# A change to a kernel

A Trainium2 kernel in raw Bass. Each change is traced through the code before it is run; then its result is given, and at the end why.

## The inputs

From the reference program:

~~~python
D_MODEL = 1024
BATCH = 1
SEQ = 1024
DEPTH = 1
MLA_HEADS = 8
MLA_NOPE = 64
MLA_ROPE = 32
MLA_V = 64
MLA_Q_RANK = 256
MLA_KV_RANK = 128
ROPE_THETA = 10000.0
DIFF_HEADS = 4
DIFF_HEAD_DIM = 64
DIFF_V = 2 * DIFF_HEAD_DIM
T5_BUCKETS = 32
T5_MAX_DIST = 128
N_EXPERTS = 32
TOP_K = 4
D_EXPERT = 1024
SWIGLU_LIMIT = 7.0
SWIGLU_ALPHA = 1.702
Q_BLOCK = 128
EXPERT_BLOCK = 128
NORM_EPS = 1e-5
NEG_INF = -1e30
OFF_KV = MLA_Q_RANK
OFF_DQ = OFF_KV + MLA_KV_RANK + MLA_ROPE
OFF_DK = OFF_DQ + DIFF_HEADS * 2 * DIFF_HEAD_DIM
OFF_DV = OFF_DK + DIFF_HEADS * 2 * DIFF_HEAD_DIM
OFF_GATE = OFF_DV + DIFF_HEADS * DIFF_V
IN_TOTAL = OFF_GATE + 2 * D_MODEL
IN_SPLITS = (OFF_KV, OFF_DQ, OFF_DK, OFF_DV, OFF_GATE)
kernel_name = "hybrid_mla_diffattn_t5_moe"
_drawn_inputs = setup_inputs
def setup_inputs(seed: int = 0) -> dict:
    key = jax.random.key(seed)
    ks = jax.random.split(key, 24)
    f32 = jnp.float32
    def nrm(k, shape, scale):
        return jax.random.normal(k, shape, f32) * scale
    mla_q_out = MLA_HEADS * (MLA_NOPE + MLA_ROPE)
    mla_kv_out = MLA_HEADS * (MLA_NOPE + MLA_V)
    x = jax.random.normal(ks[0], (BATCH, SEQ, D_MODEL), f32)
    offset = jax.random.randint(ks[1], (BATCH, 1), 0, 4096, dtype=jnp.int32)
    positions = (offset + jnp.arange(SEQ, dtype=jnp.int32)[None, :]).astype(jnp.int32)
    return {
        "x": x,
        "positions": positions,
        "norm_mix": 1.0 + nrm(ks[2], (DEPTH, D_MODEL), 0.02),
        "w_in": nrm(ks[3], (DEPTH, D_MODEL, IN_TOTAL), D_MODEL ** -0.5),
        "mla_q_norm": 1.0 + nrm(ks[4], (DEPTH, MLA_Q_RANK), 0.02),
        "w_q_b": nrm(ks[5], (DEPTH, MLA_Q_RANK, mla_q_out), MLA_Q_RANK ** -0.5),
        "mla_kv_norm": 1.0 + nrm(ks[6], (DEPTH, MLA_KV_RANK), 0.02),
        "w_kv_b": nrm(ks[7], (DEPTH, MLA_KV_RANK, mla_kv_out), MLA_KV_RANK ** -0.5),
        "diff_lambda": nrm(ks[8], (DEPTH, 4, DIFF_HEAD_DIM), 0.1),
        "diff_subln": 1.0 + nrm(ks[9], (DEPTH, DIFF_V), 0.02),
        "rel_bias": nrm(ks[10], (T5_BUCKETS, DIFF_HEADS), 0.5),
        "w_up_mla": nrm(ks[11], (DEPTH, MLA_HEADS * MLA_V, D_MODEL), (MLA_HEADS * MLA_V) ** -0.5),
        "w_up_diff": nrm(ks[12], (DEPTH, DIFF_HEADS * DIFF_V, D_MODEL), (DIFF_HEADS * DIFF_V) ** -0.5),
        "w_out": nrm(ks[13], (DEPTH, D_MODEL, D_MODEL), D_MODEL ** -0.5),
        "norm_ffn": 1.0 + nrm(ks[14], (DEPTH, D_MODEL), 0.02),
        "w_router": nrm(ks[15], (DEPTH, D_MODEL, N_EXPERTS), D_MODEL ** -0.5),
        "b_router": nrm(ks[16], (DEPTH, N_EXPERTS), 0.01),
        "w1": nrm(ks[17], (DEPTH, N_EXPERTS, D_MODEL, 2 * D_EXPERT), D_MODEL ** -0.5),
        "b1": nrm(ks[18], (DEPTH, N_EXPERTS, 2 * D_EXPERT), 0.02),
        "w2": nrm(ks[19], (DEPTH, N_EXPERTS, D_EXPERT, D_MODEL), D_EXPERT ** -0.5),
        "b2": nrm(ks[20], (DEPTH, N_EXPERTS, D_MODEL), 0.02),
        "norm_final": 1.0 + nrm(ks[21], (D_MODEL,), 0.02),
    }
def setup_inputs(seed=0):
    import zlib
    import numpy as np
    out = dict(_drawn_inputs(seed))
    spreads = {}
    factors = {'mla_q_norm': 4.626,
     'mla_kv_norm': 4.683,
     'b1': 16.43,
     'b2': 18.856,
     'norm_final': 20.755,
     'diff_subln': 16.491,
     'b_router': 3.928,
     'norm_ffn': 4.101}
    for name, (base, spread) in spreads.items():
        noise = np.random.default_rng([zlib.crc32(name.encode()), seed]).standard_normal(out[name].shape)
        drawn = base * np.exp(spread * noise) if base else spread * noise
        out[name] = __import__('jax').numpy.asarray(drawn.astype(out[name].dtype))
    for name, factor in factors.items():
        out[name] = (out[name] * factor).astype(out[name].dtype)
    return out
~~~

## The kernel

This version passes the check below. Parts that the changes do not touch are left out, as marked.

~~~python
from contextlib import ExitStack
import numpy as np
import concourse.bass as bass
from concourse import mybir
F32 = mybir.dt.float32
I32 = mybir.dt.int32
U32 = mybir.dt.uint32
ALU = mybir.AluOpType
ACT = mybir.ActivationFunctionType
AX = mybir.AxisListType.X
P = 128
SEQ = 1024
D = 1024
KT = D // P
TT = SEQ // P
HALF = 512
EPS = 1e-5
NEG = -1e30
MLA_HEADS, NOPE, ROPE, MLA_V = 8, 64, 32, 64
# ... lines 20 to 36 left out
JH = JOB // P
# ... lines 38 to 76 left out
def rope_rows():
    half = np.arange(0, ROPE, 2, dtype=np.float32) / np.float32(ROPE)
    f = np.tile(np.power(np.float32(10000.0), -half), 2 * P // ROPE)
# ... lines 80 to 95 left out
class Since:
    def __init__(self, sem, count):
        self.sem, self.count = sem, count
class Chain:
    def __init__(self, eng, sem, base=0):
        self.eng, self.sem, self.n = eng, sem, base
# ... lines 102 to 117 left out
    g.sem = lambda name: ctx.enter_context(nc.semaphore(name))
# ... lines 119 to 122 left out
    g.before = g.sb("before", [P, P])
# ... lines 124 to 159 left out
def bank(g, b, n=1):
    return g.banks[:, b * HALF:(b + n) * HALF]
DV_EARLY = 3
def stage_front(g, io):
# ... lines 164 to 174 left out
    projected, lat_out, lat_sq, lat_sum, lat_root, lat_done = (
        g.sem(n) for n in ("projected", "lat_out", "lat_sq", "lat_sum", "lat_root", "lat_done"))
    row_made, row_out, row_moved, row_flipped, bias_made, bias_masked = (
        g.sem(n) for n in ("row_made", "row_out", "row_moved", "row_flipped", "bias_made", "bias_masked"))
    g.row_made, g.row_out = row_made, row_out
    g.lat_sq, g.lat_out = lat_sq, lat_out
    value_made, value_out, angles, trig, steps = (
        g.sem(n) for n in ("value_made", "value_out", "angles", "trig", "latent_steps"))
# ... lines 183 to 200 left out
    with nc.Block() as block:
        @block.sync
        def _(sp):
# ... lines 204 to 207 left out
            half = ROPE // 2
            for to, col, n in ((0, OFF_KR, ROPE), (ROPE, OFF_KR + half, half), (ROPE + half, OFF_KR, half)):
# ... lines 210 to 332 left out
        def _(dve):
# ... lines 334 to 364 left out
            def argument(quarter, out):
                chain.step(nc.vector.tensor_scalar(turns_i, angle, 1.0 / turn, quarter, ALU.mult, ALU.add))
                chain.step(nc.vector.tensor_copy(turns, turns_i))
                src = angle
                for part in (part1, part2, part3):
                    chain.step(nc.vector.scalar_tensor_tensor(out=out, in0=turns, scalar=-float(part), in1=src, op0=ALU.mult, op1=ALU.add))
                    src = out
                chain.step(nc.vector.tensor_scalar(out, out, quarter * turn, limit, ALU.add, ALU.min))
# ... lines 373 to 375 left out
            for m in range(3):
# ... lines 377 to 381 left out
                if m == 1:
                    argument(0.25, arg_cos)
                    dve.sem_inc(angles, 1)
# ... lines 385 to 398 left out
            chain.step(nc.vector.tensor_tensor(kr, kr, rot, ALU.add))
# ... lines 400 to 435 left out
def move_pair_biases(g, io, pool):
# ... lines 437 to 441 left out
    with pool.Fori(0, TT) as i:
        for n in range(1 + DIFF_HEADS):
            pool.wait_ge(g.general_steps, GENERAL_STEPS * i + (3 + 2 + n * (1 + 2 * (BUCKETS - 1))))
            pool.sem_inc(g.carried, 1)
            pool.dma_start(io.pair_bias[n, bass.ds(i * P, P), :], v.acc if n else v.mask).then_inc(g.general_dma, 16)
            pool.wait_ge(g.general_dma, GENERAL_OUT * i + (GENERAL_IN + 16 * (n + 1)))
            pool.sem_inc(g.carried, 1)
def make_pair_biases(g, dve):
# ... lines 450 to 456 left out
    with dve.Fori(0, TT) as i:
# ... lines 458 to 461 left out
        for h in range(DIFF_HEADS):
            chain.step(nc.vector.tensor_scalar(v.acc, v.mask, v.rel[:, h:h + 1], None, ALU.add))
            for b, least in enumerate(thresholds()):
                col = b * DIFF_HEADS + h
                chain.step(nc.vector.tensor_scalar(v.tmp, v.dist, float(least), v.delta[:, col:col + 1], ALU.is_ge, ALU.mult))
                chain.step(nc.vector.tensor_tensor(v.acc, v.acc, v.tmp, ALU.add))
            dve.wait_ge(g.general_dma, GENERAL_OUT * i + (GENERAL_IN + 16 * (h + 2)))
PAIR_DMAS = 9
def load_pair(g, io, sp, hp):
# ... lines 471 to 473 left out
    half = ROPE // 2
    for k in range(2):
        for to, step, col, n in ((0, NOPE, 0, NOPE), (2 * NOPE, ROPE, NOPE, ROPE),
                                 (2 * NOPE + 2 * ROPE, ROPE, NOPE + half, half),
                                 (2 * NOPE + 2 * ROPE + half, ROPE, NOPE, half)):
# ... lines 479 to 486 left out
def side_plan():
    units = [(kind, 0, half) for kind, half in PAIR_UNITS]
    fill, done, ready, tile = [[] for u in range(MLA_STEPS)], [[] for u in range(MLA_STEPS)], [len(units)], DV_EARLY
    for p in range(MLA_HEADS // 2):
        base, spread = 2 * TT * p, ((0, 3), (1, 3), (2, 2)),
        for first in (0, 3) if p == MLA_HEADS // 2 - 1 else (0,):
            k = 0
            for r, count in spread:
                fill[base + first + r] = [(len(units), k + n) for n in range(count)]
                k += count
# ... lines 497 to 499 left out
        if p + 1 < MLA_HEADS // 2:
            for r, (kind, half) in enumerate(PAIR_UNITS):
                fill[base + TT + r] = [(len(units), n) for n in range(1 if kind == KEYS else 2)]
                done[base + TT + r].append(len(units))
                units.append((kind, p + 1, half))
            ready.append(len(units))
    return units, fill, done, ready
def stage_mla(g, io):
# ... lines 508 to 510 left out
        g.sem(n) for n in ("side_made", "side_taken", "q_rotated", "rot_steps"))
# ... lines 512 to 528 left out
    rotated = lambda n: sum(kind == ROTATE for kind, p, half in units[:n])
    unit_bank = lambda n: bank(g, (2, 3, 0, 1, 4, 5)[n] if n < len(PAIR_UNITS) else 7)
    with nc.Block() as block:
# ... lines 532 to 539 left out
        def _(pool):
            def bring_masks(general):
# ... lines 542 to 545 left out
                with pool.Fori(0, MLA_HEADS // 2) as hp:
                    for u in range(UNITS):
                        pool.wait_ge(scored, UNITS * hp + (u + 1))
                        pool.sem_inc(g.carried, 1)
                        pool.dma_start(mask[:, u % 2, :], io.pair_bias[0, (u % TT) * P:(u % TT + 1) * P, :]).then_inc(g.general_dma, 16)
                        pool.wait_ge(g.general_dma, MLA_MASKS_IN + 16 * (UNITS * hp + (u + 1)))
                        pool.sem_inc(g.carried, 1)
            either(g, pool, bring_masks)
        @block.tensor
        def _(pe):
            def attend(general):
# ... lines 557 to 560 left out
                def side(n, k):
                    kind, p, half = units[n]
                    if k == 0:
                        if n >= len(PAIR_UNITS):
                            wait_taken(n)
                        if kind == ROTATE and half == 0:
                            pe.wait_ge(w_pair, 16 * PAIR_DMAS * (p + 1))
                    cols = slice(half * HALF, (half + 1) * HALF)
# ... lines 569 to 615 left out
                for n, (kind, p, half) in enumerate(units[:len(PAIR_UNITS)]):
# ... lines 617 to 632 left out
        def _(dve):
# ... lines 634 to 638 left out
            def attend(general):
# ... lines 640 to 642 left out
                def side(n):
                    kind, p, half = units[n]
                    if kind != ROTATE:
                        return
                    cols = slice(half * HALF, (half + 1) * HALF)
# ... lines 648 to 651 left out
                    for j in range(2):
                        nc.vector.tensor_tensor(q_t[p % 2][j][NOPE:HEAD_QK, cols], rot[j * ROPE:(j + 1) * ROPE, 0, cols],
                                                rot[j * ROPE:(j + 1) * ROPE, 1, cols], ALU.add).then_inc(q_rotated, 1)
                def row_max(u):
# ... lines 656 to 658 left out
                    if general:
                        dve.wait_ge(g.general_dma, MLA_MASKS_IN + 16 * (u + 1))
                        nc.vector.tensor_tensor(s, s, mask[:, u % 2, :], ALU.add).then_inc(masked, 1)
                    else:
                        nc.vector.tensor_tensor(s[:, i * P:(i + 1) * P], s[:, i * P:(i + 1) * P], g.causal[:, :], ALU.add).then_inc(masked, 1)
# ... lines 664 to 694 left out
        def _(act):
            def attend(general):
                end, late_before = key_range(general)
                def side(n):
                    kind, p, half = units[n]
# ... lines 700 to 702 left out
                    if kind == VALUES:
                        nc.scalar.activation(at(g, V_DIFF + p * HALF, HALF), unit_bank(n), ACT.Copy).then_inc(side_taken, 1)
                        return
                    cols = slice(half * HALF, (half + 1) * HALF)
                    for j in range(2):
                        src = unit_bank(n)[j * NOPE:(j + 1) * NOPE]
                        if kind == PLAIN:
                            last = nc.scalar.activation(q_t[p % 2][j][0:NOPE, cols], src, ACT.Copy)
                        else:
                            last = nc.scalar.activation(k_t[p % 2][j][0:NOPE, cols], src, ACT.Copy, scale=MLA_SCALE)
# ... lines 713 to 718 left out
                def copy_early(u):
                    keys = min(HALF, (end(u % TT) + 1) * P)
                    act.wait_ge(turned0, u + 1)
                    nc.scalar.activation(prob_t[:, u % 2, 0:keys], bank(g, 4)[:, 0:keys], ACT.Copy).then_inc(pt_act, 1)
# ... lines 723 to 776 left out
def stage_diff(g, io):
# ... lines 778 to 788 left out
    first, second = slice(0, DIFF_DIM), slice(DIFF_DIM, P)
# ... lines 790 to 794 left out
    with nc.Block() as block:
# ... lines 796 to 802 left out
        def _(pool):
            def bring_biases(general):
# ... lines 805 to 807 left out
                with pool.Fori(0, DIFF_HEADS) as h:
                    for i in range(TT):
                        pool.wait_ge(scored, HALVES * h + (2 * i + 1))
                        pool.sem_inc(g.carried, 1)
                        pool.dma_start(pair_bias[:, i % 2, :].unsqueeze(1), io.pair_bias.rearrange("h (i p) k -> p h i k", p=P)[:, bass.ds(h + 1, 1), i, :]).then_inc(g.general_dma, 16)
                        pool.wait_ge(g.general_dma, DIFF_BIASES_IN + 16 * (TT * h + (i + 1)))
                        pool.sem_inc(g.carried, 1)
            either(g, pool, bring_biases)
        @block.tensor
        def _(pe):
            def attend(general):
# ... lines 819 to 830 left out
                def score(u, c):
# ... lines 832 to 836 left out
                    cols = slice(i * P, (i + 1) * P)
# ... lines 838 to 887 left out
        def _(dve):
# ... lines 889 to 895 left out
            nc.vector.tensor_scalar(g.lam[:, 5:6], g.lam[:, 4:5], -LAMBDA_INIT, None, ALU.add).then_inc(lam_steps, 1)
            dve.wait_ge(lam_steps, 3)
            nc.vector.tensor_copy(g.lam[:, 6:7], g.lam[:, 5:6]).then_inc(y_out, 2)
            def attend(general):
                end, late_before = key_range(general)
                ahead, fill, done = unit_plan(general)
                def low(n):
                    h, kind, c = unit_of(n, general)
                    cols, src = slice(c * HALF, (c + 1) * HALF), unit_bank(n, general)
# ... lines 905 to 914 left out
                def row_max(u):
                    h, i = divmod(u, TT)
                    keys, near = (end(i) + 1) * P, 0 if general else max(0, i - 1) * P
                    for c in range(2):
# ... lines 919 to 921 left out
                        if general:
                            dve.wait_ge(g.general_dma, DIFF_BIASES_IN + 16 * (u + 1))
                            nc.vector.tensor_tensor(sc, sc, pair_bias[:, i % 2, :], ALU.add).then_inc(biased, 1)
                        else:
                            nc.vector.tensor_tensor(sc[:, near:keys], sc[:, near:keys],
                                                    bias_t[:, h, 2 * P - (keys - near):2 * P], ALU.add).then_inc(biased, 1)
                        dve.wait_ge(biased, s + 1)
                        nc.vector.reduce_max(neg_max[:, s % HALVES:s % HALVES + 1], sc[:, 0:keys], AX, negate=True).then_inc(max_known, 1)
                def combine(u):
# ... lines 931 to 938 left out
                    nc.vector.scalar_tensor_tensor(out=prob[:, s, 0:keys], in0=prob[:, s + 1, 0:keys], scalar=share[:, i:i + 1],
                                                   in1=prob[:, s, 0:keys], op0=ALU.mult, op1=ALU.add).then_inc(combined, 1)
# ... lines 941 to 971 left out
        def _(act):
            nc.scalar.activation(g.lam[:, 2:4], g.lam[:, 0:2], ACT.Exp).then_inc(lam_steps, 1)
            def attend(general):
                end, late_before = key_range(general)
                ahead, fill, done = unit_plan(general)
                def high(n):
                    h, kind, c = unit_of(n, general)
                    cols, src = slice(c * HALF, (c + 1) * HALF), unit_bank(n, general)
                    act.wait_ge(projected, n + 1)
                    if kind == KEY:
                        k0, k1 = k_c[h % 2]
                        for out, rows in ((k0[first, cols], first), (k0[second, cols], first), (k1[second, cols], second), (k1[first, cols], second)):
                            last = nc.scalar.activation(out, src[rows], ACT.Copy)
                    else:
                        for c0, rows in ((0, first), (1, second)):
                            last = nc.scalar.activation(q_c[c0][rows, cols], src[rows], ACT.Copy, scale=DIFF_SCALE)
# ... lines 988 to 1002 left out
                def copy_early(u):
                    keys = min(HALF, (end(u % TT) + 1) * P)
                    act.wait_ge(turned0, u + 1)
                    nc.scalar.activation(prob_t[:, u % 2, 0:keys], bank(g, 4)[:, 0:keys], ACT.Copy).then_inc(pt_act, 1)
# ... lines 1007 to 1027 left out
def stage_merge(g, io):
# ... lines 1029 to 1044 left out
    with nc.Block() as block:
# ... lines 1046 to 1059 left out
        def _(pe):
# ... lines 1061 to 1072 left out
            pe.sem_inc(made, 2)
            with pe.Fori(0, KT // 2) as i:
                for s in range(2):
                    pe.wait_ge(w_tile[s], 64 * i + 64)
                    halves = [slice(h * HALF, (h + 1) * HALF) for h in range(2)]
# ... lines 1078 to 1093 left out
        def _(act):
            act.wait_ge(sub_steps, GAIN)
            nc.scalar.activation(g.ssq[:, :], g.ssq[:, :], ACT.Sqrt, scale=1.0 / DIFF_V, bias=g.eps[:, 0:1]).then_inc(sub_steps, 1)
            for n in range(0, 16, 2):
                act.wait_ge(turned, n + 1)
                if n < 8:
                    last = nc.scalar.activation(yt[:, n // 2, 0:HALF], bank(g, n % 8), ACT.Copy)
                else:
                    last = nc.scalar.activation(yt[:, n // 2, 0:HALF], bank(g, n % 8), ACT.Copy, scale=g.gain_sub[:, 1:2])
                last.then_inc(copied_a, 1)
            for k in range(KT):
                nc.scalar.activation(h_hi[:, k, :], ht[:, k, :], ACT.Copy).then_inc(h_hi_ready, 1)
            def high(s, rounds):
                act.wait_ge(w_tile[s], 64 * rounds + 64)
                nc.scalar.activation(w_parts[:, s, 0], at(g, W_MERGE + 3072 * s, 2 * SEQ).rearrange("p (b k n) -> p b k n", b=2, k=KT),
                                     ACT.Copy).then_inc(w_hi_ready, 1)
# ... lines 1110 to 1123 left out
        def _(dve):
            dve.sem_inc(merged, 2)
# ... lines 1126 to 1130 left out
            for rows in (slice(0, 16), slice(16, 32)):
# ... lines 1132 to 1148 left out
            def merge(i, last):
                for s in range(2):
                    if not (last and s == 1):
                        low(2 * i + s + 1, 1 - s)
                    for h in range(2):
# ... lines 1154 to 1158 left out
                        nc.vector.tensor_tensor(out[:, bass.ds(2 * i + s, 1), h * HALF:(h + 1) * HALF], gate[:, 2 * h, :],
                                                gate[:, 2 * h + 1, :], ALU.add).then_inc(merged, 1)
# ... lines 1161 to 1181 left out
def stage_out(g, io):
# ... lines 1183 to 1219 left out
    before, perm = at(g, ORDER + 256, JOBS)[0:JOBS], at(g, ORDER + 320, JOBS)[0:JOBS]
    rank_of, key_of = at(g, ORDER + 384, 1)[0:JOBS], at(g, ORDER + 400, 1)[0:JOBS]
    code_of = at(g, ORDER + 448, P)[0:JOBS]
    with nc.Block() as block:
# ... lines 1224 to 1285 left out
        def _(pe):
# ... lines 1287 to 1344 left out
            for t in range(TT):
# ... lines 1346 to 1352 left out
                if t == 6:
                    pe.wait_ge(keyed.sem, keyed.count + 1)
                    nc.tensor.transpose(bank(g, 3)[0:JOBS, 0:P], key, g.ident[:, :])
                    nc.tensor.transpose(bank(g, 3)[0:JOBS, P:2 * P], code, g.ident[:, :]).then_inc(counted, 1)
            pe.wait_ge(keyed.sem, keyed.count + 2)
            nc.tensor.matmul(bank(g, 0)[:, 0:JOBS], code_of, perm, start=True, stop=True).then_inc(counted, 1)
        @block.scalar
        def _(act):
# ... lines 1361 to 1376 left out
            nc.scalar.activation(gates_t, bank(g, 2, 2)[0:EXPERTS], ACT.Copy).then_inc(gates_out, 1)
            for t in range(TT):
                act.wait_ge(bias_made, t + 1)
                nc.scalar.activation(x2[:, t, :], bank(g, 4 + 2 * (t % 2), 2), ACT.Copy).then_inc(based, 1)
        @block.vector
        def _(dve):
            chain = g.chain = Chain(dve, chain_s)
            def add(t):
# ... lines 1385 to 1390 left out
                nc.vector.tensor_tensor(x2[:, t, :], bank(g, 2 * s, 2), x[:, s, :], ALU.add).then_inc(added, 1)
# ... lines 1392 to 1399 left out
            def choose(t):
                dve.wait_ge(scored, t + 1)
                nc.vector.tensor_tensor(logits[:, t, :], bank(g, 6)[:, 0:EXPERTS], b_r, ALU.add).then_inc(biased, 1)
# ... lines 1403 to 1407 left out
            def member_of(t):
                ranks = slice(t * TOP_K, (t + 1) * TOP_K)
# ... lines 1410 to 1416 left out
                nc.vector.tensor_tensor(earlier[:, t + 1, :], earlier[:, t, :], member[:, t, :], ALU.add).then_inc(ranked, 1)
                dve.wait_ge(ranked, t + 1)
            def gates_of(t):
                ranks = slice(t * TOP_K, (t + 1) * TOP_K)
# ... lines 1421 to 1427 left out
            def place_of(t):
                ranks = slice(t * TOP_K, (t + 1) * TOP_K)
                dve.wait_ge(placed, t + 1)
                chain.step(nc.vector.tensor_tensor(place[:, t, :], bank(g, 7)[:, t * EXPERTS:(t + 1) * EXPERTS], start_row, ALU.add))
# ... lines 1432 to 1438 left out
            for rows in (slice(EXPERTS, 2 * EXPERTS), slice(2 * EXPERTS, P)):
                chain.step(nc.vector.memset(at(g, B_IN + 2 * D_EXP, D)[rows], 0.0))
            dve.wait_ge(router_in, 32)
            add(0)
            for t in range(TT):
                norm(t)
                if t + 1 < TT:
                    add(t + 1)
# ... lines 1447 to 1463 left out
            for j in range(2, LIST // JOB):
                chain.step(nc.vector.scalar_tensor_tensor(out=more, in0=cnt, scalar=float(JOB * j), in1=more, op0=ALU.is_gt, op1=ALU.add))
            chain.step(nc.vector.tensor_tensor(tri2, v.tri, more.unsqueeze(1).broadcast_to([P, EXPERTS, EXPERTS]), ALU.mult))
            chain.step(nc.vector.reduce_sum(upto, tri2, AX))
            chain.step(nc.vector.tensor_scalar(g.total[:, 0:1], upto[:, EXPERTS - 1:EXPERTS], float(EXPERTS), None, ALU.add))
            chain.step(nc.vector.tensor_copy(job_e, v.job_no))
            chain.step(nc.vector.tensor_copy(job_id[:, 0:EXPERTS], v.expert_row))
            chain.step(nc.vector.tensor_scalar(job_id[:, EXPERTS:JOBS], job_e, float(EXPERTS), None, ALU.add))
# ... lines 1472 to 1477 left out
            chain.step(nc.vector.tensor_scalar(job_d, job_d, 1.0, None, ALU.add))
# ... lines 1479 to 1481 left out
            chain.step(nc.vector.scalar_tensor_tensor(out=job_d, in0=job_e, scalar=float(LIST // JOB), in1=job_d, op0=ALU.mult, op1=ALU.add))
# ... lines 1483 to 1490 left out
            chain.step(nc.vector.scalar_tensor_tensor(out=job_n, in0=job_w, scalar=-float(JOB), in1=job_n, op0=ALU.mult, op1=ALU.add))
# ... lines 1492 to 1496 left out
            chain.step(nc.vector.tensor_scalar(key[:, 0:1], key[:, 0:1], float(64 * 2 * SEQ), None, ALU.add))
            nc.vector.scalar_tensor_tensor(out=code, in0=place_f, scalar=float(CODE), in1=code, op0=ALU.mult, op1=ALU.add).then_inc(keyed.sem, 1)
            dve.wait_ge(keyed.sem, keyed.count + 1)
# ... lines 1500 to 1502 left out
            chain.step(nc.vector.tensor_scalar(b1_t[:, :, FT:], src[:, :, FT:], 1.0, None, ALU.add))
# ... lines 1504 to 1511 left out
            chain.step(nc.vector.tensor_scalar(g.job_place[:, 0:JOBS], code, 1.0 / CODE, -0.5 * MOST / CODE, ALU.mult, ALU.add))
            chain.step(nc.vector.tensor_scalar(g.job_expert[:, 0:JOBS], code, 1.0 / (CODE * LIST // JOB),
                                               -0.5 * (1 - 1.0 * (CODE - MOST) * JOB / (CODE * LIST)), ALU.mult, ALU.add))
            chain.step(nc.vector.tensor_copy(place_f, g.job_place[:, 0:JOBS]))
            chain.step(nc.vector.scalar_tensor_tensor(out=g.job_count[:, 0:JOBS], in0=place_f, scalar=-float(CODE), in1=code, op0=ALU.mult, op1=ALU.add))
# ... lines 1517 to 1547 left out
def stage_experts(g, io):
# ... lines 1549 to 1554 left out
    y_made, yg_dve, yg_act = (g.sem("moe_" + n) for n in ("y_made", "yg_dve", "yg_act"))
    act_hi_ready, act_lo_ready, w_hi_ready, w_lo_ready, piece_used = (
        g.sem("moe_" + n) for n in ("act_hi_ready", "act_lo_ready", "w_hi_ready", "w_lo_ready", "piece_used"))
    low_out, joined = Since(g.lat_sq, 6), Since(g.lat_out, 3)
    w1, w2 = weight_slots(g)
    xg, yg = tiled(g, XG, JH, D), tiled(g, YG, JH, D)
    xt, act_t = tiled(g, XT, KT, JOB), tiled(g, ACT_T, FT, JOB)
    glu, sig, lin = (tiled(g, EG + n * HALF, 2, JOB) for n in range(3))
    low_sums, low_added = at(g, EG, D)[0:P // 2], Since(g.row_made, 3)
# ... lines 1564 to 1577 left out
    weight = lambda n, h: g.entries[:, bass.ds(2 * JH * n + (2 * h + 1), 1)]
# ... lines 1579 to 1581 left out
    with nc.Block() as block:
# ... lines 1583 to 1612 left out
        def _(pool):
# ... lines 1614 to 1616 left out
            def find_rows(n, seen):
                nc.gpsimd.tensor_copy(rows_in, ent.bitcast(I32)[:, bass.ds(n, 1), :, 0]).then_inc(rows_known, 1)
                pool.wait_ge(rows_known, seen)
                pool.sem_inc(g.carried, 1)
            def scatter(halves):
                for h in range(JH):
                    rows = P if h < halves else FEW
                    pool.indirect_dma_start(out=io.acc, out_offset=bass.IndirectOffsetOnAxis(ap=rows_out[0:rows, h:h + 1], axis=0),
                                            in_=yg[0:rows, h, :], in_offset=None, compute_op=ALU.add,
                                            bounds_check=ROWS - 1, oob_is_err=True).then_inc(scattered, 16)
            def by_halves(n, step):
                count = pool.value_load(g.job_count[0:1, bass.ds(n, 1)], min_val=0, max_val=SEQ)
                with pool.If(count > P):
                    step(2)
                with pool.Else():
                    step(1)
            pool.sem_inc(yg_free, 1)
            load_entries(1)
            pool.wait_ge(g.acc_out, 16 * TT)
            for t in range(TT):
                pool.indirect_dma_start(out=io.acc, out_offset=bass.IndirectOffsetOnAxis(ap=g.row_ids[:, t:t + 1], axis=0),
                                        in_=x2[:, t, :], in_offset=None, compute_op=ALU.add,
                                        bounds_check=ROWS - 1, oob_is_err=True).then_inc(scattered, 16)
            pool.wait_ge(scattered, 16 * TT)
            total = pool.value_load(g.total[0:1, 0:1], min_val=EXPERTS, max_val=JOBS)
            with pool.Fori(0, JOBS) as n:
                with pool.If(total > n):
                    pool.wait_ge(ent_in, 16 * n + 32)
                    pool.wait_ge(x_turned, 4 * n + 4)
# ... lines 1646 to 1652 stand in the diff
                    pool.sem_inc(g.carried, 1)
                    by_halves(n, scatter)
                    pool.wait_ge(scattered, 32 * n + (16 * TT + 32))
                    pool.sem_inc(yg_free, 1)
                with pool.Else():
                    pool.nop()
            pool.wait_ge(ent_in, 16 * total + 32)
        @block.tensor
        def _(pe):
            def turn_x(halves):
                for k in range(KT):
                    for h in range(halves):
                        last = nc.tensor.transpose(bank(g, 4 + k // 2)[:, (k % 2) * JOB + h * P:(k % 2) * JOB + (h + 1) * P],
# ... lines 1666 to 1671 stand in the diff
                        last = nc.tensor.matmul(bank(g, 2 * (c % 2) + s)[:, a * JOB:a * JOB + P], w1[c][:, s, k, a * P:(a + 1) * P],
                                                xt[:, k, 0:P], start=(k == 0), stop=(k == KT - 1))
                last.then_inc(made, 1)
            def first_wide(n, c, s, rows):
# ... lines 1676 to 1681 stand in the diff
                        last = nc.tensor.matmul(sums[:, 0, :], first_part[p][:, 1, k, :], x_hi[:, k, :], start=False, stop=(k == KT - 1),
                                                skip_group_check=rows < JOB or k == KT - 1)
                    if a == 0:
                        last.then_inc(slot_used.sem, 1)
                last.then_inc(made, 1)
            def turn_next(n, next_count):
                pe.wait_ge(gathered, 32 * n + 64)
                with pe.If(next_count > P):
                    turn_x(2)
                with pe.Else():
                    turn_x(1)
            def job(n, wide, count, next_count):
                pe.wait_ge(xt_dve, 2 * n + 2)
                pe.wait_ge(xt_act, 4 * n + 4)
                for c in range(4):
                    pe.wait_ge(g.w_in[c], 32 * n + 32)
                    if c >= 2:
                        pe.wait_ge(act_ready, 4 * n + (c - 1))
# ... lines 1700 to 1710 stand in the diff
                            first_wide(n, c, s, MID)
                if not wide:
                    turn_next(n, next_count)
                halves = 2 if wide else 1
                if wide:
                    pe.sem_inc(piece_used, 2)
                pe.wait_ge(act_lo_ready, 4 * n + 3)
                for c in range(2):
                    for q in range(4 * c, 4 * c + 4):
                        pe.wait_ge(w_lo_ready, 8 * n + (q + 1))
                        if q == 3:
                            pe.wait_ge(act_lo_ready, 4 * n + 4)
                            if wide:
                                turn_next(n, next_count)
# ... lines 1725 to 1730 left out
                        for h in range(halves):
# ... lines 1732 to 1734 left out
                            else:
                                with pe.If(count > MID):
# ... lines 1737 to 1747 left out
            with nc.Fori(0, JOBS, engines=[mybir.EngineType.PE], hint_back_edge=True) as n:
                with pe.If(total > n):
                    count = pe.value_load(g.job_count[0:1, bass.ds(n, 1)], min_val=0, max_val=SEQ)
                    next_count = pe.value_load(g.job_count[0:1, bass.ds(n + 1, 1)], min_val=0, max_val=SEQ)
                    with pe.If(count < P + 1):
                        job(n, False, count, next_count)
                    with pe.Else():
                        job(n, True, count, next_count)
                with pe.Else():
                    pe.nop()
        def first_free(eng, n, p):
            if p % 2 == 0:
                eng.wait_ge(slot_used.sem, USES * n + (slot_used.count + p // 2 + 1))
            else:
                eng.wait_ge(made, 8 * n + (p + 1) // 2)
        def second_free(eng, n, q):
            if q % 4 < 3:
                eng.wait_ge(slot_used.sem, USES * n + (slot_used.count + W1_PIECES // 2 + 3 * (q // 4) + q % 4 + 1))
# ... lines 1766 to 1768 left out
        def _(act):
            def take_x(n, wide):
                if wide:
                    for k in range(KT):
                        if k % 2 == 0:
                            act.wait_ge(x_turned, 4 * n + (k // 2 + 1))
                        last = nc.scalar.activation(x_hi[:, k, :], bank(g, 4 + k // 2)[:, (k % 2) * JOB:(k % 2 + 1) * JOB], ACT.Copy,
# ... lines 1776 to 1779 left out
                for k in range(KT // 2, KT):
                    if k % 2 == 0:
                        act.wait_ge(x_turned, 4 * n + k // 2 + 1)
                    nc.scalar.activation(xt[:, k, 0:P], bank(g, 4 + k // 2)[:, (k % 2) * JOB:(k % 2) * JOB + P], ACT.Copy,
                                         scale=g.gain_ffn[:, k:k + 1]).then_inc(xt_act, 1)
            def high(n, q, wide):
# ... lines 1786 to 1791 left out
                if not wide and q >= 6:
                    act.wait_ge(piece_used, 2 * n + (q - 5))
                nc.scalar.activation(second_part(q, wide)[:, 0], piece_of(q), ACT.Copy).then_inc(w_hi_ready, 1)
            def first_high(n, p):
                if p % 4 == 0:
                    act.wait_ge(g.w_in[p // 4], 32 * n + 32)
                if p >= 4:
                    first_free(act, n, p - 4)
                nc.scalar.activation(first_part[p][:, 0], first_of(p), ACT.Copy).then_inc(v_hi_ready.sem, 1)
            def job(n, wide, count, next_count):
                def split(i):
                    if i < W1_PIECES:
                        first_high(n, i)
                    else:
                        high(n, i - W1_PIECES, True)
                w = JOB if wide else P
# ... lines 1808 to 1815 stand in the diff
                for c in range(4):
                    if wide:
                        split(4 * c + 4)
                        take_low(c, 0)
                        split(4 * c + 5)
                    act.wait_ge(g_ready, 8 * n + 2 * c + 2)
                    nc.scalar.activation(sig[:, :, 0:w], glu[:, :, 0:w], ACT.Sigmoid, scale=ALPHA).then_inc(s_ready, 1)
                    if wide:
                        split(4 * c + 6)
                        take_low(c, 1)
                        split(4 * c + 7)
                    act.wait_ge(act_ready, 4 * n + (c + 1))
                    nc.scalar.activation(act_hi[:, 2 * c:2 * c + 2, 0:w], act_t[:, 2 * c:2 * c + 2, 0:w], ACT.Copy).then_inc(act_hi_ready, 1)
                    if not wide and c < 3:
                        high(n, 2 * c, False)
                        high(n, 2 * c + 1, False)
                if wide:
                    for q in range(4, 6):
                        high(n, q, wide)
                    with act.If(next_count > P):
                        take_x(n + 1, True)
                    with act.Else():
                        take_x(n + 1, False)
                else:
                    take_x(n + 1, False)
                for q in range(6, 8):
                    high(n, q, wide)
                def next_high():
                    with act.If(next_count > P):
                        for p in range(3):
                            second_free(act, n, p + 4)
                            first_high(n + 1, p)
                    with act.Else():
                        act.nop()
                def whole(halves):
                    act.wait_ge(yg_free, n + 1)
                    for h in range(halves):
                        act.wait_ge(y_made, 4 * n + (3 + h if wide else 4))
                        nc.scalar.activation(yg[:, h, HALF:], bank(g, 2 + h), ACT.Copy, scale=weight(n, h)).then_inc(yg_act, 1 if wide else 2)
                if not wide:
# ... lines 1856 to 1866 stand in the diff
                    nc.scalar.activation(low_sums[:, HALF:], bank(g, 3)[P // 2:P], ACT.Copy).then_inc(yg_act, 1)
            act.sem_inc(yg_act, 2)
            first_high(0, 0)
            take_x(0, True)
            for p in range(1, 3):
                first_high(0, p)
            total = act.value_load(g.total[0:1, 0:1], min_val=EXPERTS, max_val=JOBS)
            with act.Fori(0, JOBS) as n:
                with act.If(total > n):
                    count = act.value_load(g.job_count[0:1, bass.ds(n, 1)], min_val=0, max_val=SEQ)
                    next_count = act.value_load(g.job_count[0:1, bass.ds(n + 1, 1)], min_val=0, max_val=SEQ)
                    with act.If(count > P):
                        job(n, True, count, next_count)
                    with act.Else():
                        job(n, False, count, next_count)
# ... lines 1882 to 1890 left out
        def _(dve):
# ... lines 1892 to 1907 left out
                part = second_part(q, wide)
                nc.vector.tensor_tensor(part[:, 1], piece_of(q), part[:, 0], ALU.subtract).then_inc(w_lo_ready, 1)
            def first_low(n, p):
                dve.wait_ge(v_hi_ready.sem, W1_PIECES * n + (v_hi_ready.count + p + 1))
                nc.vector.tensor_tensor(first_part[p][:, 1], first_of(p), first_part[p][:, 0], ALU.subtract).then_inc(v_lo_ready.sem, 1)
            def job(n, wide, count, next_count, expert):
                def split(i):
                    if i < W1_PIECES:
                        first_low(n, i)
                    else:
                        low(n, i - W1_PIECES, True)
                w = JOB if wide else P
                if wide:
                    first_low(n, 3)
                else:
# ... lines 1923 to 1929 stand in the diff
                    last.then_inc(joined.sem, 1)
                    dve.wait_ge(joined.sem, 8 * n + (joined.count + 2 * c + s + 1))
                    nc.vector.tensor_scalar(dst, dst, limit, None, ALU.min).then_inc(ready, 2)
                def plain(c, s):
                    dst, ready, limit = ((glu, g_ready, LIMIT), (lin, l_ready, LIMIT + 1.0))[s]
                    dve.wait_ge(made, 8 * n + 2 * c + s + 1)
                    for a in range(2):
                        nc.vector.tensor_scalar(dst[:, a, 0:w], bank(g, 2 * (c % 2) + s)[:, a * JOB:a * JOB + w],
                                                b1_t[:, bass.ds(expert, 1), s * FT + 2 * c + a], limit, ALU.add, ALU.min).then_inc(ready, 1)
                for c in range(4):
                    if wide:
                        split(4 * c + 4)
                        join(c, 0)
                        split(4 * c + 5)
# ... lines 1944 to 1958 left out
                    fs = slice(2 * c, 2 * c + 2)
# ... lines 1960 to 1962 left out
                    if wide:
                        with dve.If(count > MID):
                            low_act(act_lo[:, fs, 0:JOB], slice(0, JOB)).then_inc(act_lo_ready, 1)
                        with dve.Else():
                            low_act(act_lo[:, fs, 0:P], slice(0, P))
                            low_act(act_hi[:, fs, MID:JOB], slice(P, MID)).then_inc(act_lo_ready, 1)
                    else:
                        low_act(act_lo[:, fs, 0:P], slice(0, P)).then_inc(act_lo_ready, 1)
# ... lines 1971 to 1977 left out
                        take_x(n + 1, True)
                    with dve.Else():
                        take_x(n + 1, False)
                else:
                    take_x(n + 1, False)
                for q in range(6, 8):
                    low(n, q, wide)
                def next_low():
                    with dve.If(next_count > P):
                        for p in range(3):
                            first_low(n + 1, p)
                    with dve.Else():
                        dve.nop()
                def whole(halves):
# ... lines 1992 to 2020 stand in the diff
                first_low(0, p)
            total = dve.value_load(g.total[0:1, 0:1], min_val=EXPERTS, max_val=JOBS)
            with dve.Fori(0, JOBS) as n:
                with dve.If(total > n):
                    expert = dve.value_load(g.job_expert[0:1, bass.ds(n, 1)], min_val=0, max_val=EXPERTS - 1)
                    count = dve.value_load(g.job_count[0:1, bass.ds(n, 1)], min_val=0, max_val=SEQ)
                    next_count = dve.value_load(g.job_count[0:1, bass.ds(n + 1, 1)], min_val=0, max_val=SEQ)
                    with dve.If(count > P):
                        job(n, True, count, next_count, expert)
                    with dve.Else():
                        job(n, False, count, next_count, expert)
                with dve.Else():
                    dve.nop()
            dve.wait_ge(end.gain_in, 16)
# ... lines 2035 to 2089 left out
~~~

## The check

Each version is built for the chip and then run in the instruction-level simulator with its race detector on. The run must end, and the outputs must be finite and agree with the reference within bounds. A version can fail by a data race, a semaphore race, a deadlock, NaN or inf, wrong values, a read of memory that it has not written, or a refusal by the build. The simulator fills memory that was never written with NaN and refuses most reads of bytes that still belong to an earlier tile.

## Change 1, to the kernel above

~~~diff
--- before.py
+++ after.py
@@ -1646,7 +1646,7 @@
                     find_rows(n + 1, 2 * n + 2)
                     by_halves(n + 1, lambda halves: gather_rows(g, io, pool, halves))
                     load_entries(n + 2)
-                    pool.wait_ge(yg_dve, 2 * n + 4)
+                    pool.wait_ge(yg_dve, 3 * n + 6)
                     pool.wait_ge(yg_act, 2 * n + 4)
                     nc.gpsimd.tensor_copy(rows_out, ent.bitcast(I32)[:, bass.ds(n, 1), :, 0]).then_inc(rows_known, 1)
                     pool.wait_ge(rows_known, 2 * n + 3)
@@ -1666,6 +1666,13 @@
                                                    xg[:, h, k * P:(k + 1) * P], g.ident[:, :])
                     if k % 2 == 1:
                         last.then_inc(x_turned, 1)
+            def bank_free(n, b):
+                if b < 2:
+                    pe.wait_ge(yg_dve, 3 * n + (b + 1))
+                else:
+                    pe.wait_ge(yg_act, 2 * n + (b - 1))
+                if b == 3:
+                    pe.wait_ge(yg_dve, 3 * n + 3)
             def first_narrow(n, c, s):
                 for a in range(2):
                     for k in range(KT):
@@ -1676,6 +1683,8 @@
                 for a in range(2):
                     p = 4 * c + 2 * s + a
                     pe.wait_ge(v_lo_ready.sem, W1_PIECES * n + (v_lo_ready.count + p + 1))
+                    if c == 0:
+                        bank_free(n, 2 * s + a)
                     sums = wide_sums(c, s, a)
                     for k in range(KT):
                         nc.tensor.matmul(sums[:, :, 0:rows], first_part[p][:, 0, k, :], x_both[:, :, k, 0:rows], start=(k == 0), stop=(k == KT - 1))
@@ -1700,11 +1709,9 @@
                     for s in range(2):
                         if not wide:
                             if c < 2:
-                                pe.wait_ge((yg_dve, yg_act)[c], 2 * n + (s + 1))
+                                bank_free(n, 2 * c + s)
                             first_narrow(n, c, s)
                             continue
-                        if c == 0:
-                            pe.wait_ge((yg_dve, yg_act)[s], 2 * n + 2)
                         with pe.If(count > MID):
                             first_wide(n, c, s, JOB)
                         with pe.Else():
@@ -1808,8 +1815,10 @@
                 if wide:
                     first_high(n, 3)
                 else:
-                    act.sem_inc(low_out.sem, 8)
+                    act.sem_inc(low_out.sem, 9)
                 def take_low(c, s):
+                    if c == 0 and s == 0:
+                        act.wait_ge(yg_dve, 3 * n + 3)
                     act.wait_ge(made, 8 * n + 2 * c + s + 1)
                     b = 4 * (c % 2) + 2 * s
                     nc.scalar.activation((glu, lin)[s], bank(g, b, 2).rearrange("p (a y t) -> p a y t", a=2, y=2)[:, :, 1, :], ACT.Copy).then_inc(low_out.sem, 1)
@@ -1856,11 +1865,12 @@
                     whole(1)
                     return
                 with act.If(count > MID):
+                    act.sem_inc(low_out.sem, 1)
                     next_high()
                     whole(2)
                 with act.Else():
                     act.wait_ge(y_made, 4 * n + 2)
-                    nc.scalar.activation(low_sums[:, 0:HALF], bank(g, 1)[P // 2:P], ACT.Copy)
+                    nc.scalar.activation(low_sums[:, 0:HALF], bank(g, 1)[P // 2:P], ACT.Copy).then_inc(low_out.sem, 1)
                     next_high()
                     whole(1)
                     act.wait_ge(y_made, 4 * n + 4)
@@ -1923,7 +1933,7 @@
                     dve.sem_inc(joined.sem, 8)
                 def join(c, s):
                     dst, ready, limit = ((glu, g_ready, LIMIT), (lin, l_ready, LIMIT + 1.0))[s]
-                    dve.wait_ge(low_out.sem, 8 * n + (low_out.count + 2 * c + s + 1))
+                    dve.wait_ge(low_out.sem, 9 * n + (low_out.count + 2 * c + s + 1))
                     for a in range(2):
                         last = nc.vector.scalar_tensor_tensor(out=dst[:, a, :], in0=wide_sums(c, s, a)[:, 0, :], scalar=b1_t[:, bass.ds(expert, 1), s * FT + 2 * c + a],
                                                               in1=dst[:, a, :], op0=ALU.add, op1=ALU.add)
@@ -1992,29 +2002,31 @@
                     dve.wait_ge(yg_free, n + 1)
                     for h in range(halves):
                         dve.wait_ge(y_made, 4 * n + (1 + h if wide else 2))
-                        nc.vector.tensor_scalar(yg[:, h, 0:HALF], bank(g, h), weight(n, h), None, ALU.mult).then_inc(yg_dve, 1 if wide else 2)
+                        nc.vector.tensor_scalar(yg[:, h, 0:HALF], bank(g, h), weight(n, h), None, ALU.mult).then_inc(yg_dve, h + 1 if wide else 3)
                 if wide:
                     with dve.If(count > MID):
                         whole(2)
-                        dve.sem_inc(low_added.sem, 2)
+                        dve.sem_inc(low_added.sem, 1)
                         next_low()
                     with dve.Else():
                         whole(1)
+                        upper = slice(0, P // 2)
+                        def add_low(c):
+                            half = low_sums[:, c * HALF:(c + 1) * HALF]
+                            return nc.vector.tensor_tensor(half, half, bank(g, 1 + 2 * c)[upper], ALU.add)
+                        dve.wait_ge(low_out.sem, 9 * n + (low_out.count + 9))
+                        add_low(0).then_inc(yg_dve, 1)
                         next_low()
                         dve.wait_ge(yg_act, 2 * n + 4)
-                        upper = slice(0, P // 2)
-                        for c in range(2):
-                            last = nc.vector.tensor_tensor(low_sums[:, c * HALF:(c + 1) * HALF], low_sums[:, c * HALF:(c + 1) * HALF],
-                                                           bank(g, 1 + 2 * c)[upper], ALU.add)
-                        last.then_inc(low_added.sem, 1)
-                        dve.wait_ge(low_added.sem, 2 * n + (low_added.count + 1))
+                        add_low(1).then_inc(low_added.sem, 1)
+                        dve.wait_ge(yg_dve, 3 * n + 5)
+                        dve.wait_ge(low_added.sem, n + (low_added.count + 1))
                         nc.vector.tensor_scalar(yg[upper, 1, :], low_sums, weight(n, 1)[upper], None, ALU.mult).then_inc(yg_dve, 1)
-                        dve.wait_ge(yg_dve, 2 * n + 4)
-                        dve.sem_inc(low_added.sem, 1)
+                        dve.wait_ge(yg_dve, 3 * n + 6)
                 else:
                     whole(1)
-                    dve.sem_inc(low_added.sem, 2)
-            dve.sem_inc(yg_dve, 2)
+                    dve.sem_inc(low_added.sem, 1)
+            dve.sem_inc(yg_dve, 3)
             first_low(0, 0)
             take_x(0, True)
             for p in range(1, 3):
~~~

### Trace

1. Hunks in order.
   - Pool: the `yg_dve` wait becomes `3 * n + 6`.
   - PE: new `bank_free(n, b)` on `yg_dve` and `yg_act`. It is called in `first_wide` for c == 0 and in the narrow path for c < 2, and replaces the two old waits.
   - ACT: `low_out` goes to 9 per job (`sem_inc` 9 when narrow). `take_low(0, 0)` waits `yg_dve` 3n+3. The count > MID branch adds 1, and the copy of bank 1 into `low_sums` adds 1.
   - DVE: `join` uses 9n. `whole` increments `yg_dve` by h+1 or 3. `add_low` is split in two, `low_added` goes to 1 per job, and the start value of `yg_dve` becomes 3.

2. Does each path give `yg_dve` exactly 3?
   - Narrow: `3` from `whole(1)`.
   - Wide above MID: h=0 gives 1, h=1 gives 2.
   - Wide up to MID: `whole(1)` gives 1, `add_low(0)` 1, the final `tensor_scalar` 1.
   - With the start of 3, job 0 runs 3 to 6, job 1 runs 6 to 9, and job n ends at 3n+6. Pool's wait is that value. The inner waits 3n+5 and 3n+6 are the values after `add_low(0)` and after the last `tensor_scalar`.

3. Does each path give `yg_act` 2 and `low_added` 1?
   - `yg_act` is 2 when narrow, 1+1 above MID, and 1 plus the second `low_sums` copy in the MID branch. Job n therefore ends at 2n+4, which DVE waits for before `add_low(1)`.
   - `low_added` is a `sem_inc` of 1 in two branches and `add_low(1)` in the third. Before job n it is at base+n, so the wait n+count+1 needs this job's own increment.

4. `low_out`: eight `take_low` increments plus one in either wide branch, or 9 when narrow. At job 0, `join` waits base+1 to base+8 and `add_low(0)` waits base+9. At job 1 the range is base+10 to base+18. The counts agree.

5. Bank 0 in job n: PE waits 3n+1. Job n-1 started at 3n, so 3n+1 is `whole` h=0, the read of bank 0. For n=0 the start value 3 meets all three thresholds.

6. Bank 1: PE waits 3n+2.
   - Above MID the value jumps from 3n+1 to 3n+3 on the read of bank 1.
   - In the MID branch 3n+2 is `add_low(0)`, which reads `bank(g, 1)[0:64]`. It follows the wait for 9n+9, ACT's copy of rows 64 to 127 of the same bank. Both readers are finished before PE writes.

7. Banks 2 and 3.
   - Bank 2 waits `yg_act` 2n+1, the first ACT read.
   - Bank 3 waits 2n+2 and also `yg_dve` 3n+3. In the MID branch `add_low(1)` reads bank 3 and increments only `low_added`. The last `tensor_scalar` follows the wait on that and supplies 3n+3, so the DVE read is covered.
   - Indices: wide c=0 uses `2 * s + a`, matching ACT's `b = 4 * (c % 2) + 2 * s`. Narrow uses `2 * c + s` for c < 2, matching its bank expression. The body of `wide_sums` is left out.

8. What else did the removed wide wait on full `yg_dve` protect? `low_sums` lies at EG over 1024 words, on top of `glu` and `sig`.
   - `made` for s=0 now follows only banks 0 and 1, so it no longer shows that the last DVE read of `low_sums` is over. The new `act.wait_ge(yg_dve, 3 * n + 3)` closes this before ACT writes `glu`. `sig` comes later on ACT, after `g_ready`.
   - In a narrow next job DVE itself writes `glu`, after its own wait for 3n+6. ACT then writes `sig` only after `g_ready`.

9. Does `add_low(0)` read `low_sums[:, 0:HALF]` before it is written? The copy carries the ninth increment and DVE waits for it. The second half follows `yg_act` 2n+4. The final multiply reads both halves after 3n+5 and `low_added`, so the same-engine read after write is covered. The adds take one PSUM operand and one SBUF operand, both on partitions 0 to 63, which VectorE allows.

10. Deadlock in the MID branch: DVE now waits for ACT's copy before `next_low`. That copy waits `y_made` 4n+2, the first column half, which needs nothing from `next_low`. ACT then runs `next_high` and its second copy, and DVE finishes. In job n+1 ACT's `take_low(0, 0)` waits 3n+6, which needs only work ACT has already issued. `split(4)` before it needs p=0 on PE, which asks for 3n+4 only. No cycle appears.

11. Can `act.sem_inc(low_out.sem, 9)` in a narrow job overtake the copy's ninth increment from a preceding MID job?
    - Between them ACT waits `yg_free` and `y_made` 4n+4, and issues two more activations. None of those waits depends on the copy.
    - The Trainium skill's PSUM page says the sequencer waits only for dispatch of earlier instructions, so a bare semaphore increment is not a completion signal. Strictly, DVE's wait for 9n+9 could then be met early, and this handoff is possible if the last wide job is of MID size.
    - In practice the copy precedes two other activations in ACT's strict FIFO, and ACT stops at `y_made` 4n+4, a later column half on PE, before reaching the increment. All increments of this semaphore come from ACT in program order, so in a run the copy lands long before. Whether the detector objects to the pair is not decided by the printed lines.

12. MID followed by wide: the next `low_out` increment comes from `take_low(0, 0)`, behind `yg_dve` 3n+6, hence after DVE's wait. Above MID, the bare increment follows the eighth `take_low` through `act_ready`, which needs its `join`. Both are ordered.

13. `yg` slots: DVE writes `yg[upper, 1, :]` after `yg_free` n+1, and Pool scatters after 3n+6 and 2n+4. Every DVE and ACT write is counted.

14. Weighing: counts, banks and the overlaid `low_sums` all close. The riskiest new access is ACT's early write of `glu`, closed by `act.wait_ge(yg_dve, 3 * n + 3)`. The remaining risk is step 11, a possible semaphore race at the change from a MID job to a narrow one. No certain fault was found, so a pass is expected.

Verdict before the run: it passes the check (chance of passing: 62 in 100).

### Result

The version failed with a semaphore race.

~~~text
SemaphoreRace: Activation (I-15097) increments semaphore 141:lat_sq from 114 to 123 and is not ordered after DVE (I-15688)'s wait for it >= 114, which can be met by Activation (I-15063) (incremented it to 114) and also by this update: on hardware the wait may pass after either.
~~~

## Trying a fix

Step 11 found this pair. With `low_out.count` 6 and n = 11, DVE I-15688 is `add_low(0)`'s wait for 114, I-15063 the MID copy, and I-15097 job 12's bare 9. ACT must wait for its copy's increment before reaching that `sem_inc`.

~~~diff
--- before.py
+++ after.py
@@ -1874,4 +1874,5 @@
                     next_high()
                     whole(1)
+                    act.wait_ge(low_out.sem, 9 * n + (low_out.count + 9))
                     act.wait_ge(y_made, 4 * n + 4)
                     nc.scalar.activation(low_sums[:, HALF:], bank(g, 3)[P // 2:P], ACT.Copy).then_inc(yg_act, 1)
~~~

ACT passes the new wait only after the copy's increment has landed, so the 9 of a following narrow job comes after every increment that DVE's wait counts. The count is the one DVE uses, no total changes, and the copy is already issued, so no cycle arises. The bare 1 above MID is ordered through `act_ready`. What remains is a fault hidden behind this one, or a register shortage from the extra `9 * n` on ACT; both look small. Chance of passing: 87 in 100.

The patched version passed the check.

The run confirms that the wait before `act.wait_ge(y_made, 4 * n + 4)` ends the race; the patched version was not run on a chip. It cures the fault and keeps the whole change. ACT gives up going on before its copy has landed. The try's "ACT must wait for its copy's increment" is too strong: a narrow job's `act.wait_ge(yg_dve, 3 * n + 3)` before the nine would also order it, after DVE's wait (not run).

## Why change 1 failed

For a wait for at least a count, an increment that it does not count but that could also meet it is safe only when ordered after the wait, or after the increments that the wait counted. The narrow job's bare nine had neither. Before the change the last wait on `low_out` was the eighth `join`, and ACT reached its bare increment behind its own wait for `act_ready`. That DVE raises `act_ready` after the join is inferred, since the line that raises it is left out.

On a chip, an early pass would add to unwritten `low_sums`. The Trainium skill says a sequencer increment does not wait for completion, but ACT's `y_made` waits come between, so harm is unclear (not run).

The trace in hindsight. Step 11 found the exact pair and then let it go: "All increments of this semaphore come from ACT in program order, so in a run the copy lands long before." It had just established that no wait between depends on the copy, and called a bare increment no completion signal. Likely timing was then put in place of order, and the check's behaviour was left undecided, although semaphore races are a listed failure. The missing test was whether ACT waits, before the nine, either for its own copy's increment or for anything that DVE raises after its own wait. The printed ACT tail shows only `yg_free` and `y_made`; the patched version adds the first of the two.

Step 12 used the link through `act_ready` for the count > MID branch, yet no such link was asked for here. Step 14 called the `glu` write the riskiest new access, kept step 11 only as a remaining risk, and still expected a pass. The counts in steps 2 to 7 hold.

To carry over. When a wait is added to a counting semaphore, check that every increment that it does not count but that could also meet it, above all a bare catch-up `sem_inc` at the start of the next iteration's other branch, is ordered either after that wait or after the increments that it counts. Something that the waiting engine raises after the wait can give the first order, and a wait for the counted increments the second.
